# A change to a kernel

A Trainium2 kernel in raw Bass. Each change is traced through the code before it is run; then its result is given, and at the end why.

## The inputs

From the reference program:

~~~python
D_MODEL = 1024
BATCH = 1
SEQ = 512
DEPTH = 1
GRID_W = 64
CTX_LEN = 256
H_RET = 4
RET_DK = 128
RET_DV = 128
RET_W = H_RET * RET_DV
H_GDN = 4
GDN_DK = 128
GDN_DV = 128
GDN_W = H_GDN * GDN_DV
SHORT_CONV = 3
CHUNK = 128
ROPE_BASE = 10000.0
N_STATE = 2 * RET_W + 2 * GDN_W + 4 * H_GDN
N_QUERY = 2 * RET_W + 2 * GDN_W + 2 * D_MODEL
N_IN = N_STATE + N_QUERY
N_EXPERTS = 64
TOP_K = 8
N_GROUPS = 8
TOPK_GROUPS = 4
D_EXPERT = 256
D_SHARED = 256
ROUTED_SCALE = 2.5
EXPERT_BLOCK = 128
EPS = 1e-6
D_MIX = D_MODEL
CONV_CH = D_MIX // 2
CONV_WIDTH = 31
N_HEADS = 8
HEAD_DIM = (D_MIX - CONV_CH) // N_HEADS
ATTN_W = N_HEADS * HEAD_DIM
NA_ROWS = 8
NA_COLS = 16
QB_W = 16
KB_W = 32
N_EXPERTS_2 = 16
D_EXPERT_2 = 2048
EC_FACTOR = 2
N_MOD = 6
NEG_INF = -1e30
W_IN_COLS = 2 * CONV_CH + 3 * ATTN_W
_drawn_inputs = setup_inputs
def setup_inputs(seed=0):
    out = dict(first_inputs(seed))
    for name, value in second_inputs(seed + 1).items():
        if name != "x":
            out[name + "_2"] = value
    return out
def setup_inputs(seed=0):
    import zlib
    import numpy as np
    out = dict(_drawn_inputs(seed))
    spreads = {}
    factors = {'norm_mix_post': 3.65,
     'norm_ffn_post': 5.486,
     'ret_gn_w': 4.362,
     'gdn_norm_w': 4.1,
     'ctx_2': 3.268,
     'b_mod_2': 4.5,
     'norm_mix_g_2': 8.0,
     'conv_b_2': 8.0,
     'conv_ln_g_2': 8.0,
     'conv_ln_b_2': 8.0,
     'rpb_2': 8.0,
     'norm_ffn_g_2': 8.0}
    for name, (base, spread) in spreads.items():
        noise = np.random.default_rng([zlib.crc32(name.encode()), seed]).standard_normal(out[name].shape)
        drawn = base * np.exp(spread * noise) if base else spread * noise
        out[name] = jnp.asarray(drawn.astype(out[name].dtype))
    for name, factor in factors.items():
        out[name] = (out[name] * factor).astype(out[name].dtype)
    return out
~~~

## The kernel

This version passes the check below. Parts that the changes do not touch are left out, as marked.

~~~python
from contextlib import ExitStack
import concourse.bass as bass
import numpy as np
from concourse import mybir
ALU = mybir.AluOpType
ACT = mybir.ActivationFunctionType
F32 = mybir.dt.float32
I32 = mybir.dt.int32
U32 = mybir.dt.uint32
AX = mybir.AxisListType.X
EPS = 1e-6
NX, NC = 4, 2
NT = NX + NC
def mask_tables():
# ... lines 15 to 26 left out
        same = (r64 // (2 * s)) == (c64 // (2 * s))
# ... lines 28 to 54 left out
    cols, at = {}, 0
    for k, v in t.items():
        cols[k] = (at, v.shape[1])
        at += v.shape[1]
    return np.concatenate([np.asarray(v, np.float32) for v in t.values()], 1), cols
# ... lines 60 to 64 left out
    def up(self, *step):
        self.n += self.unit
        assert self.total is None or self.n <= self.table[step], (step, self.n)
        if self.total is None:
            self.table[step] = self.n
        return self.sem, self.unit
    def at(self, *step):
        return self.sem, self.table[step] if self.total is not None else 0
    def now(self):
        return self.sem, self.n
    def end(self):
        return self.sem, self.total
class Signals:
    def __init__(self, nc, ctx):
        self.nc, self.ctx, self.by = nc, ctx, {}
# ... lines 80 to 83 left out
    def dma(self, name):
        return self(name, 16)
# ... lines 86 to 93 left out
        self.arena, self.at, self.hi = arena, lo, hi
# ... lines 95 to 99 left out
def per_row(ap, n, m):
    return ap.rearrange("p (n o) -> p n o", o=1).broadcast_to([128, n, m])
def per_col(ap, n):
    return ap.rearrange("p (o m) -> p o m", o=1).broadcast_to([128, n, ap.shape[1]])
def heads(ap):
    return ap.rearrange("p (h n) -> p h n", h=4)
def hs(h):
    return slice(h * 128, (h + 1) * 128)
class Kernel:
    W = 53100
    def __init__(self, nc, ctx, I, out):
        self.nc, self.I, self.out = nc, I, out
        self.S = Signals(nc, ctx)
        self.arena = ctx.enter_context(nc.sbuf_tensor("arena", [128, self.W], F32))
        self.ps = [ctx.enter_context(nc.psum_tensor(f"b{i}", [128, 512], F32)) for i in range(8)]
        cst = Area(self.arena, 0, self.W)
        self.CT = cst(NCONST)
        self.C = {k: self.CT[:, a:a + n] for k, (a, n) in CCOLS.items()}
        self.ident = self.C["ident"]
        self.C["iota64"] = self.C["iota"][:, 0:64]
        self.X0 = cst.at
        self.X = cst(4096).rearrange("p (t d) -> p t d", t=4)
        self.R0 = cst.at
        self.G1, self.A2, self.S2, self.G2 = cst(1024), cst(1024), cst(1024), cst(1024)
        self.msb = cst(1536).rearrange("p (b n) -> p b n", b=3)
        self.small, self.small_at = cst(1024), 0
        self.base1 = cst.at
        ar = self.area(self.base1)
        self.HT = ar(8 * 768).rearrange("p (k n) -> p k n", k=8)
        self.keep1 = ar.at
        self.eps = self.tiny(1)
# ... lines 131 to 138 left out
    def area(self, lo, hi=None):
        return Area(self.arena, lo, hi or self.W)
    def tiny(self, n):
        self.small_at += n
        assert self.small_at <= 1024
        return self.small[:, self.small_at - n:self.small_at]
class Norm:
    def __init__(self, K, name, tiles, bufs, trash, ssc, dstT, banks, shared=True):
        self.shared = shared
        self.K, self.name, self.tiles, self.bufs, self.trash = K, name, tiles, bufs, trash
        self.ssc, self.dstT, self.banks = ssc, dstT, banks
        S = K.S
        self.mm, self.dve, self.act, self.pool = S("norm_mm"), S("norm_dve"), S("norm_act"), S("norm_pool")
    def bank(self, i, half):
        return self.K.ps[self.banks[(2 * i + half) % len(self.banks)]]
# ... lines 154 to 156 left out
        e.activation(self.trash, self.tiles[i][0], ACT.Square, accum_out=r).then_inc(*self.act.up(n, "sq", i))
        e.wait_ge(*self.act.at(n, "sq", i))
        e.activation(r, r, ACT.Sqrt, bias=self.K.eps, scale=1.0 / 1024).then_inc(*self.act.up(n, "rms", i))
    def scale(self, e, i):
        n, nb, r = self.name, len(self.bufs), self.ssc[:, i:i + 1]
        src, A, _, _ = self.tiles[i]
# ... lines 163 to 167 left out
        e.scalar_tensor_tensor(out=self.bufs[i % nb], in0=src, scalar=r, in1=A, op0=ALU.mult, op1=ALU.mult).then_inc(*self.dve.up(n, "scaled", i))
# ... lines 169 to 171 left out
        e.tensor_tensor(b, b, self.tiles[i][2], ALU.add).then_inc(*(self.pool if self.shared else self.dve).up(n, "row", i))
    def row(self, e, i):
        e.wait_ge(*(self.pool if self.shared else self.dve).at(self.name, "row", i))
    def transpose(self, e, i):
        n, nb, N = self.name, len(self.bufs), len(self.banks)
        self.row(e, i)
        for half in range(2):
            before = 2 * i + half - N
            if before >= 0:
                e.wait_ge(*(self.dve if self.shared and before % 2 else self.act).at(n, *self.last(before % 2), before // 2))
            for q in range(4):
                x = e.transpose(self.bank(i, half)[:, hs(q)], self.bufs[i % nb][:, hs(half * 4 + q)], self.K.ident)
            x.then_inc(*self.mm.up(n, i, half))
    def last(self, half):
        return ("out",) if self.shared or half else ("first",)
    def out_act(self, e, i):
        n, col = self.name, self.tiles[i][3]
        for half in range(1 if self.shared else 2):
            e.wait_ge(*self.mm.at(n, i, half))
            e.activation(self.dstT[:, half * 4:half * 4 + 4, col:col + 128], heads(self.bank(i, half)[:, :]),
                         ACT.Copy).then_inc(*self.act.up(n, *self.last(half), i))
    def out_dve(self, e, i):
        n, col = self.name, self.tiles[i][3]
        e.wait_ge(*self.mm.at(n, i, 1))
        e.tensor_copy(self.dstT[:, 4:8, col:col + 128], heads(self.bank(i, 1)[:, :])).then_inc(*self.dve.up(n, "out", i))
    def run_act(self, e, ready):
        for i in range(len(self.tiles)):
            ready(e, i)
            self.square(e, i)
        for i in range(len(self.tiles)):
            self.out_act(e, i)
    def run_dve(self, e):
        for i in range(len(self.tiles)):
            self.scale(e, i)
            if not self.shared:
                self.shift(e, i)
            elif i:
                self.out_dve(e, i - 1)
        if self.shared:
            self.out_dve(e, len(self.tiles) - 1)
# ... lines 212 to 214 left out
    def transposes(self, e):
        for i in range(len(self.tiles)):
            self.transpose(e, i)
# ... lines 218 to 221 left out
    def done(self, e):
        self.out(e, len(self.tiles) - 1)
class Rows:
    def __init__(self, K, name, rows, gains, banks):
        self.K, self.name, self.rows, self.gains, self.banks = K, name, rows, gains, banks
        S = K.S
        self.mm, self.dve, self.act = S("rows_mm"), S("rows_dve"), S("rows_act")
    def spread(self, e, n):
        N = len(self.banks)
        _, j, sel, _, _ = self.rows[n]
        for h in range(2):
            i = 2 * n + h
            if i >= N:
                b = (i - N) // 2
                e.wait_ge(*(self.act if self.rows[b][3] is None else self.dve).at(self.name, b, (i - N) % 2))
            g, b = (2 * j + h) % 4, (2 * j + h) // 4
            r = slice(32 * g, 32 * g + 2)
            e.matmul(self.K.ps[self.banks[i % N]][:, :], self.K.C[sel][r, :], self.K.msb[r, b, :],
                     start=True, stop=True).then_inc(*self.mm.up(self.name, n, h))
    def take_act(self, e, n):
        dst, _, _, gain, _ = self.rows[n]
        if gain is None:
            for h in range(2):
                e.wait_ge(*self.mm.at(self.name, n, h))
                e.activation(dst[:, h * 512:(h + 1) * 512], self.K.ps[self.banks[(2 * n + h) % len(self.banks)]][:, :],
                             ACT.Copy).then_inc(*self.act.up(self.name, n, h))
    def take_dve(self, e, n):
        dst, _, _, gain, plus = self.rows[n]
        if gain is not None:
            for h in range(2):
                cs = slice(h * 512, (h + 1) * 512)
                e.wait_ge(*self.mm.at(self.name, n, h))
                e.scalar_tensor_tensor(out=dst[:, cs], in0=self.K.ps[self.banks[(2 * n + h) % len(self.banks)]][:, :],
                                       scalar=plus, in1=self.gains[:, gain, cs],
                                       op0=ALU.add, op1=ALU.mult).then_inc(*self.dve.up(self.name, n, h))
    def done(self, e):
        for n, row in enumerate(self.rows):
            last = all((r[3] is None) != (row[3] is None) for r in self.rows[n + 1:])
# ... lines 260 to 340 stand in the diff
    ar = K.area(K.keep1)
    K.FM = FM = ar(12 * 772).rearrange("p (b n) -> p b n", b=12)
    K.RK = RK = ar(3072).rearrange("p (t n) -> p t n", t=6)
    K.RV = RV = ar(3072).rearrange("p (t n) -> p t n", t=6)
    K.RQ = RQ = ar(2048).rearrange("p (t n) -> p t n", t=4)
    GABf = ar(96)
    K.GAB = GABf.rearrange("p (t n) -> p t n", t=6)
    K.keep2 = ar.at
# ... lines 349 to 354 left out
    lgs = K.tiny(24)
    K.lg, K.alog, K.dtb = lgs[:, 0:8], lgs[:, 8:16], lgs[:, 16:24]
    came_w = [S.dma("win0"), S.dma("win1")]
    came_ab, came_cw, came_lg = S.dma("wab"), S.dma("convw"), S.dma("decays")
    mm, dve, act_, pool_ = S("proj_mm"), S("proj_dve"), S("proj_act"), S("proj_pool")
    K.proj_act, K.proj_dve, K.proj_pool, K.came_lg = act_, dve, pool_, came_lg
    SC = 128.0 ** -0.5
    groups = []
    for ci, (kind, b0) in enumerate((("g", 0), ("v", 4), ("q", 8)), 1):
# ... lines 364 to 370 left out
    for ci, (kind, M, tiles) in enumerate((("rk", RK, 6), ("rv", RV, 6)), 4):
        groups += [(kind, ci, M[:, t, :], t, "A") for t in range(tiles)]
    of = lambda ci: [i for i, g in enumerate(groups) if g[1] == ci]
    by = lambda i: act_ if groups[i][4] == "A" else dve
# ... lines 375 to 381 stand in the diff
        for ci in range(1, 7):
            if ci > 2:
# ... lines 384 to 391 stand in the diff
                e.wait_ge(*by(i - 8).at("out", i - 8))
            p, w = ps[i % 8], wr[ci % 2]
            if kind == "ab":
# ... lines 395 to 400 left out
            for k in range(8):
                if kind == "abT":
                    _, lo, n = where
                    r = slice(32 * (k % 4), 32 * (k % 4) + 32)
# ... lines 405 to 410 stand in the diff
            x.then_inc(*mm.up(i))
    def width(i):
        kind, where = groups[i][0], groups[i][3]
        return 96 if kind == "ab" else where[2] if kind in ("abT", "g", "v", "q") else 512
    def take_act(e, i):
        e.wait_ge(*mm.at(i))
        e.activation(groups[i][2], ps[i % 8][:, 0:width(i)], ACT.Copy,
                     scale=SC if groups[i][0] == "rk" else 1.0).then_inc(*act_.up("out", i))
    def take_dve(e, i):
# ... lines 420 to 426 stand in the diff
                    n = 772 if b < 8 else 514
                    e.wait_ge(*dve.at("conv", b))
                    e.activation(FM[:, b, 1:n - 1], cv[b % 2][:, 1:n - 1], ACT.Silu).then_inc(*act_.up("silu", b))
# ... lines 430 to 436 stand in the diff
        e.wait_ge(*came_cw.at())
        e.wait_ge(*pool_.at("pad", 3))
# ... lines 439 to 451 left out
            e.scalar_tensor_tensor(out=mid, in0=src[:, 2:n], scalar=cw[:, b, 2:3], in1=mid,
                                   op0=ALU.mult, op1=ALU.add).then_inc(*dve.up("conv", b))
# ... lines 454 to 460 stand in the diff
        K.rope_k.pool(e)
    K.wrq, K.came_wrq = wr[0], came_w[0]
    K.rope_k = Rope(K, "k", RK)
    K.rope_q = Rope(K, "q", RQ)
    return pe, dve_, act, pool, sp
class Rope:
    def __init__(self, K, name, M):
        C, S = K.C, K.S
# ... lines 469 to 474 left out
    def dve(self, e):
# ... lines 476 to 480 left out
        e.tensor_tensor(self.t1, u[2], u[1], ALU.subtract).then_inc(*v.up(n, "first"))
        e.tensor_tensor(self.t2, self.t2, u[0], ALU.add).then_inc(*v.up(n, "done"))
# ... lines 483 to 487 left out
class ModRows:
    def __init__(self, K, mring, mres):
        S, I = K.S, K.I
        self.K, self.mring = K, mring
# ... lines 492 to 496 left out
        self.came_b, self.out = S.dma("modbias"), S.dma("modout")
        self.mm, self.dve = S("modrow_mm"), S("modrow_dve")
# ... lines 499 to 505 left out
    def sp(self, e, n):
        j = n // 16
        _, bm, _, b, dst = self.blocks[j]
# ... lines 509 to 511 left out
        if n % 16 == 0:
            if j > 2:
                e.wait_ge(*self.out.at(j - 1))
            e.dma_start(dst, bm[:, b, :]).then_inc(*self.came_b.up(j))
# ... lines 516 to 528 left out
    def take(self, e, n):
        if n % 16 == 15:
# ... lines 531 to 533 left out
            e.wait_ge(*self.came_b.at(j))
# ... lines 535 to 537 left out
def by_heads(K):
    S, FM, ps = K.S, K.FM, K.ps
    ar = K.area(K.keep2)
    ar(128), ar(36)
    K.KT = KT = ar(3072).rearrange("p (h n) -> p h n", h=4)
    K.QT = QT = ar(2048).rearrange("p (h n) -> p h n", h=4)
    K.KM = KM = ar(3072).rearrange("p (t n) -> p t n", t=6)
    K.VM = VM = ar(3072).rearrange("p (t n) -> p t n", t=6)
    K.keep3 = ar.at
# ... lines 547 to 549 left out
    SC = 128.0 ** -0.5
    mm, dve, act_, pool_ = S("heads_mm"), S("heads_dve"), S("heads_act"), S("heads_pool")
    K.heads_mm, K.heads_dve, K.heads_act, K.heads_pool = mm, dve, act_, pool_
    col = lambda t: 1 + 128 * t if t < 4 else 515 + 128 * (t - 4)
# ... lines 554 to 613 left out
            e.tensor_scalar(r, r, SC, None, ALU.mult).then_inc(*dve.up("scaled", name))
# ... lines 615 to 632 left out
        for name, M, tiles, last in (("k", KM, 6, 11), ("q", GQ, 4, 15)):
# ... lines 634 to 639 left out
            e.tensor_tensor(sqs[:, 0:n * 128].rearrange("p (a d) -> p a d", d=128), m3, m3, ALU.mult).then_inc(*pool_.up("sq", name))
# ... lines 641 to 649 left out
def retention(K):
    S, C, ps = K.S, K.C, K.ps
# ... lines 652 to 660 left out
    ar = K.area(K.keep3)
    QS = [ar(512), ar(512)]
    K.keep4 = ar.at
    ra = K.area(K.R0, K.R0 + 4096)
    K.RO = RO = ra(2048).rearrange("p (t n) -> p t n", t=4)
    K.GO = ra(2048).rearrange("p (t n) -> p t n", t=4)
# ... lines 667 to 669 left out
    K.LA = LA = K.tiny(48).rearrange("p (t n) -> p t n", t=6)
    K.BE = BE = K.tiny(48).rearrange("p (t n) -> p t n", t=6)
# ... lines 672 to 674 left out
    mm, dve, act_, pool_ = S("ret_mm"), S("ret_dve"), S("ret_act"), S("ret_pool")
    K.ret = (mm, dve, act_, pool_)
    orders = ((4, 5, 0, 1, 2, 3), (5, 4, 3, 2, 1, 0))
    T = [("kt", t) for t in range(6)] + [("qt", t) for t in range(4)]
    groups = T + [("scan", s, d) for s in range(5) for d in range(2)]
    groups += [("sc", 0), ("sc", 1), ("o", 0), ("sc", 2), ("o", 1), ("sc", 3), ("o", 2), ("o", 3)]
    bank = {g: ps[i % 7] for i, g in enumerate(groups)}
# ... lines 682 to 735 left out
        e.activation(CD, lg, ACT.Exp, scale=128.0).then_inc(*act_.up("cd"))
# ... lines 737 to 745 left out
        e.activation(w1, w1, ACT.Exp, scale=-1.0).then_inc(*act_.up("exp"))
# ... lines 747 to 755 left out
        e.tensor_tensor(DT, DT, per_col(C["up"], 4), ALU.mult).then_inc(*dve.up("dt", 0))
# ... lines 757 to 825 left out
def delta_rule(K):
    S, C, ps = K.S, K.C, K.ps
# ... lines 828 to 838 left out
    rows = ModRows(K, mring, gw(512))
    mm, dve, act_, pool_ = S("gdn_mm"), S("gdn_dve"), S("gdn_act"), S("gdn_pool")
    K.gdn = (mm, dve, act_, pool_)
    K.modrows = rows
# ... lines 843 to 848 left out
    first = {}
# ... lines 850 to 852 left out
    half = lambda b: slice(64 * b, 64 * b + 64)
# ... lines 854 to 877 left out
    bank = {x: ps[i % 7] for i, x in enumerate(order)}
    before = {x: order[i - 7] for i, x in enumerate(order) if i >= 7}
# ... lines 880 to 909 left out
    def pe_small(e, n, u):
        s, d, t = units[n]
        B = sets[n % 3]
        X, XT, P, BT = B["XX"][:, 0:256], B["XX"][:, 256:512], B["A"][:, 0:256], B["BT"]
# ... lines 914 to 941 left out
    def pe_large(e, n, u):
        s, d, t = units[n]
        B = sets[n % 3]
# ... lines 945 to 1000 left out
    def act_small(e, n, kind, lv):
        s, d, t = units[n]
        B = sets[n % 3]
# ... lines 1004 to 1012 left out
    def act_large(e, n, ph):
        s, d, t = units[n]
        B = sets[n % 3]
# ... lines 1016 to 1049 left out
    def dve_small(e, n, ph):
        s, d, t = units[n]
        B = sets[n % 3]
        XX = B["XX"]
# ... lines 1054 to 1078 left out
    def dve_large(e, n, ph):
        s, d, t = units[n]
        B = sets[n % 3]
# ... lines 1082 to 1092 left out
            e.tensor_scalar(B["A"], B["ET"], 0.0, None, ALU.max).then_inc(*dve.up(n, "A"))
# ... lines 1094 to 1101 left out
                e.scalar_tensor_tensor(out=B["A"][:, hs(h)], in0=bank[n, "K"][:, hs(h)], scalar=be[:, h:h + 1], in1=B["A"][:, hs(h)],
                                       op0=ALU.mult, op1=ALU.mult).then_inc(*dve.up(n, "K"))
# ... lines 1104 to 1125 left out
                    e.tensor_copy(S_[d], p[:, :]).then_inc(*dve.up(n, "S"))
# ... lines 1127 to 1130 left out
                    e.tensor_tensor(S_[d], S_[d], p[:, :], ALU.add).then_inc(*dve.up(n, "S"))
# ... lines 1132 to 1138 left out
    def pool_small(e, n, ph):
        s, d, t = units[n]
        B = sets[n % 3]
# ... lines 1142 to 1150 left out
        if ph == 5:
            e.tensor_tensor(heads(B["bv"]), heads(VM[:, t, :]), per_row(be, 4, 128), ALU.mult).then_inc(*pool_.up(n, "bv"))
        elif ph == 7:
            e.wait_ge(*act_.at(n, "tail"))
            e.tensor_tensor(heads(B["kt"]), heads(KM[:, t, :]), per_row(B["neg"][:, 0:4], 4, 128), ALU.mult).then_inc(*pool_.up(n, "kt"))
        elif ph == 9 and t < 4:
            e.tensor_tensor(heads(B["qe"]), QT[:, :, t * 128:t * 128 + 128], heads(B["EG"]), ALU.mult).then_inc(*pool_.up(n, "qe"))
    def pool_large(e, n, ph):
        s, d, t = units[n]
        B = sets[n % 3]
        inclT, stri = ("up", "slo") if d == 0 else ("lo", "sup")
        if ph == 0:
            e.wait_ge(*act_.at(n, "A"))
            e.tensor_tensor(heads(B["A"]), heads(B["A"]), per_col(C[stri], 4), ALU.mult).then_inc(*pool_.up(n, "A"))
        elif ph == 1 and t < 4:
            e.wait_ge(*act_.at(n, "ET"))
            e.tensor_tensor(heads(B["ET"]), heads(B["ET"]), per_col(C[inclT], 4), ALU.mult).then_inc(*pool_.up(n, "ET"))
# ... lines 1168 to 1173 left out
def mixer_out(K):
    S, C, I, ps, HT, X = K.S, K.C, K.I, K.ps, K.HT, K.X
    RO, GO = K.RO, K.GO
    ar = K.area(K.keep1)
# ... lines 1178 to 1181 left out
    GT = ar(8192).rearrange("p (t n) -> p t n", t=4)
    gw2 = ar(1024)
    wr = [ar(4096) for _ in range(3)]
    cx = ar(2048).rearrange("p (t d) -> p t d", t=2)
    A1c, S1c = GT[:, 2, 1024:2048], GT[:, 3, 1024:2048]
    GZf, RGf = GZ.rearrange("p t n -> p (t n)"), RG.rearrange("p t n -> p (t n)")
    RYf, GYf = RYT.rearrange("p h n -> p (h n)"), GYT.rearrange("p h n -> p (h n)")
    K.KFc = KFc = RYf[:, 0:1024].rearrange("p (b n) -> p b n", b=4)
    K.VTc = VTc = RYf[:, 1024:2048].rearrange("p (t n) -> p t n", t=2)
    K.A1x, K.S1x = GYf[:, 0:1024], GYf[:, 1024:2048]
    cbufs = [GT[:, i, 1024:2048] for i in range(2)]
    K.ss2 = ss2 = K.tiny(20)
    K.H2T = K.area(K.base1)(4096).rearrange("p (k n) -> p k n", k=8)
    r1, r2, r3 = K.tiny(16), K.tiny(16), K.tiny(16)
    K.ssm = ssm = K.tiny(12)
# ... lines 1197 to 1200 left out
    MT = K.area(K.keep1)(4096).rearrange("p (k n) -> p k n", k=8)
    HTc = K.area(K.base1 + 4096)(2048).rearrange("p (k n) -> p k n", k=8)
    came_gnw, came_x, came_gain, came_rows = S.dma("gnw"), S.dma("xagain"), S.dma("gainsout"), S.dma("rows2")
    came_w = [S.dma(f"wout{i}") for i in range(3)]
    mm, dve, act_, pool_ = S("out_mm"), S("out_dve"), S("out_act"), S("out_pool")
# ... lines 1206 to 1212 stand in the diff
                               (K.A1x, 1, "selx", 0, 1.0)], gw2.rearrange("p (n d) -> p n d", n=1), range(4, 8))
    norm_c = Norm(K, "mix2c", [(cx[:, i, :], A1c, S1c, i * 128) for i in range(2)], cbufs, RGf[:, 0:1024],
                  ss2[:, 4:6], HTc, range(4))
    norm = Norm(K, "ffn1", [(X[:, t, :], K.A2, K.S2, t * 128) for t in range(4)],
                [GZf[:, 0:1024], GZf[:, 1024:2048], RGf[:, 1024:2048], RGf[:, 0:1024]], RGf[:, 0:1024],
                ssm[:, 4:8], K.H2T, (0, 1, 2, 3, 6, 7, 4, 5))
    K.norm2, K.rows_first2 = norm, rows2
    came_cx, came_gain2, K.came_h2 = S.dma("cx2"), S.dma("gains2"), S.dma("h2rows")
# ... lines 1221 to 1224 left out
    groups += [("mt", t, h) for t in range(4) for h in range(2)]
    bank = {g: ps[i % 8] for i, g in enumerate(groups)}
# ... lines 1227 to 1235 left out
    def sp(e):
# ... lines 1237 to 1239 left out
        for n in range(10):
            if n == 9:
                e.wait_ge(*mm.at("go", 3, 1))
# ... lines 1243 to 1255 stand in the diff
        rows.done(e)
        all_of(e, K.modrows.out)
        e.dma_start(K.msb, K.modd).then_inc(*came_rows.up())
        for t in range(4):
            if t == 3:
                e.wait_ge(*mm.at("wo", 3, 0))
                e.dma_start(wr[2], I["w_in_2"][4]).then_inc(*came_w[2].up("v"))
            e.wait_ge(*norm.pool.at("ffn1", "row", t))
            e.dma_start(K.h2d[t * 128:(t + 1) * 128, :], norm.bufs[t]).then_inc(*kept.up(t))
    def pe(e):
        all_of(e, *K.gdn[1:])
        all_of(e, K.modrows.dve)
        for i, g in enumerate(groups):
            if i >= 8:
                evacuated(e, groups[i - 8])
            p = bank[g]
            if g[0] == "gate":
                _, n, t = g
                if t == 0:
                    e.wait_ge(*came_w[n % 3].at(n))
# ... lines 1276 to 1285 left out
            elif g[0] in ("ro", "go"):
                kind, t, c = g
                if (t, c) == (0, 0):
                    n = 6 if kind == "ro" else 7
                    e.wait_ge(*came_w[n % 3].at(n))
                    e.wait_ge(*act_.at("gyt", 2))
                    e.wait_ge(*dve.at("gyt", 3))
                w = heads(wr[0 if kind == "ro" else 1])
# ... lines 1294 to 1296 left out
            else:
                _, t, half = g
                e.wait_ge(*dve.at("merged", t, 1))
                for q in range(4):
                    x = e.transpose(p[:, hs(q)], GT[:, t, hs(half * 4 + q)], K.ident)
# ... lines 1302 to 1311 stand in the diff
        wo(e, 1)
        e.wait_ge(*act_.at("wo", 0, 1))
# ... lines 1314 to 1316 left out
        wo(e, 2)
        e.wait_ge(*act_.at("wo", 1, 1))
# ... lines 1319 to 1321 left out
        wo(e, 3)
# ... lines 1323 to 1326 left out
        e.wait_ge(*act_.at("wo", 3, 1))
        e.wait_ge(*act_.at("k", 1))
        rows2.spread(e, 2)
        rows2.spread(e, 3)
        e.wait_ge(*rows2.dve.at("block2", 3, 1))
        norm.transpose(e, 2)
# ... lines 1333 to 1340 stand in the diff
                x = e.matmul(ps[2 * t + c][:, :], MT[:, k, hs(t)], w[:, k, :], start=(k == 0), stop=(k == 7))
            x.then_inc(*mm.up("wo", t, c))
    def context(e, kind, i):
        p = ps[(4, 5, 0, 1)[i] if kind == "k" else 2 + i]
        if i == 0:
            e.wait_ge(*came_w[1 if kind == "k" else 2].at(kind))
        if (kind, i) == ("k", 0):
            e.wait_ge(*act_.at("wo", 2, 1))
# ... lines 1349 to 1361 left out
    def act(e):
        all_of(e, *K.gdn)
        for n in range(6):
            for t in range(4):
                e.wait_ge(*mm.at("gate", n, t))
                dst = (RG, GZ)[n][:, t, :] if n < 2 else GT[:, t, (n - 2) * 512:(n - 1) * 512]
                e.activation(dst, bank["gate", n, t][:, :], ACT.Silu if n < 2 else ACT.Sigmoid).then_inc(*act_.up("gate", n, t))
            if n == 1:
                e.wait_ge(*dve.at("sums"))
                e.activation(r2, r2, ACT.Sqrt, bias=K.eps, scale=1.0 / 128).then_inc(*act_.up("sqrt", 2))
                e.activation(r3, r3, ACT.Sqrt, bias=K.eps, scale=1.0 / 128).then_inc(*act_.up("sqrt", 3))
        for kind, dst in (("ryt", RYT), ("gyt", GYT)):
            for t in (0, 2):
                e.wait_ge(*mm.at(kind, t))
                e.activation(dst[:, :, hs(t)], heads(bank[kind, t][:, :]), ACT.Copy).then_inc(*act_.up(kind, t))
        for t in range(4):
            e.wait_ge(*mm.at("mt", t, 0))
            e.activation(MT[:, 0:4, hs(t)], heads(bank["mt", t, 0][:, :]), ACT.Copy).then_inc(*act_.up("mt", t, 0))
        for n in range(4):
            rows.take_act(e, n)
        e.wait_ge(*came_cx.at("block2"))
        norm_c.square(e, 0)
        norm_c.square(e, 1)
        for t in range(4):
            O = GT[:, t, 0:1024]
            for c in range(2):
                e.wait_ge(*mm.at("wo", t, c))
                e.activation(O[:, c * 512:(c + 1) * 512], ps[2 * t + c][:, :], ACT.Copy).then_inc(*act_.up("wo", t, c))
            e.wait_ge(*act_.now())
            e.wait_ge(*norm.act.now())
            e.activation(RGf[:, 0:1024], O, ACT.Square, accum_out=ssm[:, t:t + 1]).then_inc(*act_.up("sq", t))
            e.wait_ge(*act_.now())
            e.activation(ssm[:, t:t + 1], ssm[:, t:t + 1], ACT.Sqrt, bias=K.eps, scale=1.0 / 1024).then_inc(*act_.up("rms", t))
# ... lines 1395 to 1422 left out
    def dve_(e):
# ... lines 1424 to 1451 left out
        for t in range(4):
            for c in range(2):
                for kind, at in (("ro", 0), ("go", 1024)):
                    cs = slice(at + c * 512, at + (c + 1) * 512)
                    e.wait_ge(*mm.at(kind, t, c))
                    e.tensor_tensor(GT[:, t, cs], GT[:, t, cs], bank[kind, t, c][:, :], ALU.mult).then_inc(*dve.up(kind, t, c))
                cs = slice(c * 512, (c + 1) * 512)
# ... lines 1459 to 1515 left out
def experts(K):
# ... lines 1517 to 1543 left out
    cols = ar(8)
# ... lines 1545 to 2074 left out
def combine(K):
    S, ps, X = K.S, K.ps, K.X
# ... lines 2077 to 2080 left out
    trash, trash2 = late(1024), late(1024)
# ... lines 2082 to 2146 left out
def projections2(K):
    S, I, ps, HT = K.S, K.I, K.ps, K.HT
# ... lines 2149 to 2160 left out
    came_w = [S.dma("win2_0"), S.dma("win2_1"), S.dma("win2_2")]
# ... lines 2162 to 2258 left out
def attention(K):
# ... lines 2260 to 2344 left out
    def spread(e, n):
        e.wait_ge(*dve.at("p", n))
        if n:
            copied(e, n - 1)
        for part in range(3):
            for k in range(4):
                j = part * 4 + k
                x = e.transpose(ps[3 + part][:, hs(k)], SB[n % 2][:, j // 6, hs(j % 6)], K.ident)
            x.then_inc(*mm.up("spread", n, part))
# ... lines 2354 to 2381 left out
    def act(e):
        all_of(e, *K.proj2)
        for n in range(20):
            if n < 16:
# ... lines 2386 to 2390 left out
                for i in range(2):
                    j = 2 * n + i
                    e.activation(SB[n % 2][:, i, :], SB[n % 2][:, i, :], ACT.Exp, bias=mx[:, j:j + 1],
                                 accum_out=mx2[:, j:j + 1]).then_inc(*act_.up("exp", n, i))
# ... lines 2395 to 2456 left out
def mixer_out2(K):
    S, ps, X = K.S, K.ps, K.X
    YAT, YCT, YM, wo = K.YAT, K.YCT, K.YM, K.wo
# ... lines 2460 to 2474 left out
    def bank(g):
        return g[1] if g[0] == "yct" else 5 + (2 * g[1] + g[2]) % 3
# ... lines 2477 to 2523 left out
    def dve_(e):
# ... lines 2525 to 2529 left out
        for g in groups[4:]:
            _, t, c = g
            cs = slice(c * 512, (c + 1) * 512)
# ... lines 2533 to 2547 left out
def experts2(K):
    S, C, I, ps, X = K.S, K.C, K.I, K.ps, K.X
# ... lines 2550 to 2565 left out
    gfin, G2h, tokens = ar(1024), ar(512), K.msb.rearrange("p b n -> p (b n)")[:, 0:512]
# ... lines 2567 to 2590 left out
    def sp(e):
        all_of(e, *K.att)
        e.dma_start(K.wrt2, I["w_rt_2"].rearrange("p k n -> p (k n)")).then_inc(*K.came_wr2.up())
        for i, (kind, n, q, *part) in enumerate(pieces):
# ... lines 2595 to 2610 left out
            cs = slice(part[0] * 2048, part[0] * 2048 + 2048) if part else slice(0, 4096)
# ... lines 2612 to 2740 left out
    def dve_(e):
# ... lines 2742 to 2770 left out
        for n in range(17):
# ... lines 2772 to 2787 left out
            if n < 16:
                for c in range(2):
                    e.wait_ge(*mm.at("hidT", n, c))
                    e.tensor_copy(HT2[n % 2][:, c * 4:c * 4 + 4, :], heads(ps[5][:, :])).then_inc(*dve.up("hidT", n, c))
# ... lines 2792 to 2805 left out
    def final(e, t):
        r = ss2[:, 12 + t:13 + t]
        e.wait_ge(*act_.at("rms", t))
        e.reciprocal(r, r).then_inc(*dve.up("rms", t))
        e.wait_ge(*dve.now())
        e.wait_ge(*came_gf.end())
        e.scalar_tensor_tensor(out=X[:, t, :], in0=X[:, t, :], scalar=r, in1=gfin, op0=ALU.mult, op1=ALU.mult).then_inc(*dve.up("final", t))
    def pool(e):
        opened(e)
        e.wait_ge(*norm.pool.at("ffn2", "row", 3))
# ... lines 2816 to 2820 left out
        e.wait_ge(*dve.at("pairs"))
        for q in range(8):
            if q >= 2:
                e.wait_ge(*mm.at("tokens", q - 2, 1))
            e.indirect_dma_start(XG[q % 2], None, K.h2d, off(IDP.bitcast(U32)[:, q:q + 1])).then_inc(*came_xg[q % 2].up(q))
    return pe, dve_, act, pool, sp
def build(nc, I, out):
    ctx = ExitStack()
# ... lines 2829 to 2857 left out
def layouts(i):
    f = lambda k: np.asarray(i[k])
    A = {"consts": CONSTS}
    A["x"], A["ctx"] = f("x")[0], f("ctx")[0]
    col = lambda v: v.reshape(8, 128).T
    A["cT"] = np.stack([col(f("c")[0]), col(f("c_ctx"))], 2)
    def mod_weights(w):
        return w.reshape(8, 128, 3, 4, 2, 256).transpose(2, 0, 1, 4, 3, 5).reshape(3, 8, 128, 2048)
    A["w_mod"] = mod_weights(f("w_mod")[0])
    def mod_rows(b):
        o = np.zeros((128, 3, 512), np.float32)
        for j in range(12):
# ... lines 2870 to 2875 stand in the diff
    kp = lambda m: m.reshape(8, 128, -1).transpose(1, 0, 2)
    at = [0, 512, 1024, 1536, 2064, 3088, 2576, 3600, 4112, 4624, 5136, 5648]
    A["w_in"] = np.stack([kp(w[:, a:a + 512]) for a in at])
# ... lines 2879 to 2883 left out
    A["convw"] = np.stack([b.T for b in blocks], 1)
    A["small"] = rows(f("ret_log_decay")[0].reshape(8), f("gdn_a_log")[0].reshape(8),
                      f("gdn_dt_bias")[0].reshape(8)).reshape(128, 24)
    A["gnw"] = rows(np.concatenate([f("ret_gn_w")[0], f("gdn_norm_w")[0]])).reshape(128, 1024)
    kq = lambda m: m.reshape(-1, 128, m.shape[1]).transpose(1, 0, 2)
    A["w_ro"], A["w_go"] = (kq(f(n)[0]).reshape(128, 4096) for n in ("w_ret_out", "w_gdn_out"))
    wo = kq(f("w_o")[0])
    A["w_o"] = np.stack([wo[:, :, :512], wo[:, :, 512:]]).reshape(2, 128, 4096)
# ... lines 2892 to 2918 left out
    wo = kq(f("w_out_2")[0])
# ... lines 2920 to 2935 left out
~~~

## The check

Each version is built for the chip and then run in the instruction-level simulator with its race detector on. The run must end, and the outputs must be finite and agree with the reference within bounds. A version can fail by a data race, a semaphore race, a deadlock, NaN or inf, wrong values, a read of memory that it has not written, or a refusal by the build. The simulator fills memory that was never written with NaN and refuses most reads of bytes that still belong to an earlier tile.

## Change 1, to the kernel above

~~~diff
--- before.py
+++ after.py
@@ -260,81 +260,121 @@
             if last:
                 e.wait_ge(*(self.act if row[3] is None else self.dve).at(self.name, n, 1))
 def first_rows(K):
-    S, C, I, ps, msb = K.S, K.C, K.I, K.ps, K.msb
-    ar = K.area(K.keep1)
-    A1x, S1x, A1c, S1c = ar(1024), ar(1024), ar(1024), ar(1024)
-    cx = ar(2048).rearrange("p (t d) -> p t d", t=2)
-    gains = ar(1024).rearrange("p (n d) -> p n d", n=1)
-    ring = [ar(6144) for _ in range(3)]
-    ss = K.tiny(6)
-    piece = lambda k: ring[k // 3][:, (k % 3) * 2048:(k % 3 + 1) * 2048]
+    S, C, I, ps, msb, HT = K.S, K.C, K.I, K.ps, K.msb, K.HT
+    rows_at = K.area(K.R0, K.R0 + 4096)
+    hb, trash = [rows_at(1024) for _ in range(3)], rows_at(1024)
+    low, high = K.area(K.keep1, K.keep1 + 17716), K.area(K.keep1 + 27708)
+    cx = high(2048).rearrange("p (t d) -> p t d", t=2)
+    ring = [low(2048) for _ in range(7)] + [high(2048)]
+    ss, modcol, mods, scales = K.tiny(6), K.tiny(24), K.tiny(32), K.tiny(16)
     came_w = [S.dma(f"modw{k}") for k in range(8)]
     came_c, came_c2, came_b, came_const = S.dma("cvec"), S.dma("cvec2"), S.dma("modb"), S.dma("consts")
-    came_gain, came_x, came_cx = S.dma("gains"), S.dma("x"), S.dma("cx")
+    came_t = [S.dma("x"), S.dma("gains"), S.dma("cx")]
     mm, dve, act_ = S("first_mm"), S("first_dve"), S("first_act")
-    rows = Rows(K, "first", [(S1c, 0, "selc", None, 0.0), (A1c, 1, "selc", 0, 1.0),
-                             (S1x, 0, "selx", None, 0.0), (A1x, 1, "selx", 0, 1.0)], gains, range(3, 8))
-    hb = [ring[0][:, i * 1024:(i + 1) * 1024] for i in range(3)]
-    norm = Norm(K, "mix1", [(K.X[:, i, :], A1x, S1x, i * 128) if i < 4 else (cx[:, i - 4, :], A1c, S1c, i * 128)
-                            for i in range(6)], hb, ring[1][:, 0:1024], ss, K.HT, range(8), shared=False)
-    K.norm1, K.first_mm = norm, mm
+    tiles = [K.X[:, i, :] for i in range(4)] + [cx[:, i, :] for i in range(2)]
+    K.first = dve
+    x_rows = I["x"].rearrange("(t p) d -> p t d", p=128)
+    pairs = lambda ap: ap.rearrange("p (n o) -> p n o", o=2)
+    def bank(i, half):
+        return ps[2 + (2 * i + half) % 6]
     def sp(e):
         e.dma_start(K.scT[0], I["cT"]).then_inc(*came_c.up())
+        e.dma_start(K.X[:, 0:2, :], x_rows[:, 0:2, :]).then_inc(*came_t[0].up("x", 0))
+        e.dma_start(K.CT, I["consts"]).then_inc(*came_const.up())
         e.dma_start(K.scT[1], I["cT_2"]).then_inc(*came_c2.up())
-        e.dma_start(msb[:, 0, :], I["bmod"][:, 0, :]).then_inc(*came_b.up("first"))
         for k in range(0, 8, 2):
-            e.dma_start(piece(k), I["w_mod"][0, k]).then_inc(*came_w[k].up())
-        e.dma_start(K.CT, I["consts"]).then_inc(*came_const.up())
-        e.dma_start(cx, I["ctx"].rearrange("(t p) d -> p t d", p=128)).then_inc(*came_cx.up("first"))
+            e.dma_start(ring[k], I["w_mod"][0, k]).then_inc(*came_w[k].up())
     def act(e):
+        e.dma_start(K.X[:, 2:4, :], x_rows[:, 2:4, :]).then_inc(*came_t[1].up("x", 1))
+        e.dma_start(cx, I["ctx"].rearrange("(t p) d -> p t d", p=128)).then_inc(*came_t[2].up("x", 2))
+        e.dma_start(modcol, I["modcol"]).then_inc(*came_b.up("first"))
         for k in range(1, 8, 2):
-            e.dma_start(piece(k), I["w_mod"][0, k]).then_inc(*came_w[k].up())
-        e.dma_start(gains, I["gains"][:, 0:1, :]).then_inc(*came_gain.up("first"))
-        e.dma_start(K.X, I["x"].rearrange("(t p) d -> p t d", p=128)).then_inc(*came_x.up("first"))
+            e.dma_start(ring[k], I["w_mod"][0, k]).then_inc(*came_w[k].up())
         e.wait_ge(*came_c.at())
         e.activation(K.scT[0], K.scT[0], ACT.Silu).then_inc(*act_.up("silu", 0))
         e.wait_ge(*came_c2.at())
         e.activation(K.scT[1], K.scT[1], ACT.Silu).then_inc(*act_.up("silu", 1))
-        for n in range(4):
-            rows.take_act(e, n)
-        def ready(e, i):
-            if i == 0:
-                e.wait_ge(*came_x.at("first"))
-                e.wait_ge(*mm.at("rows"))
-                e.wait_ge(*dve.at("eps"))
-            if i == 4:
-                e.wait_ge(*came_cx.at("first"))
-        norm.run_act(e, ready)
+        e.wait_ge(*dve.at("eps"))
+        for i in range(6):
+            r = ss[:, i:i + 1]
+            e.wait_ge(*came_t[i // 2].at("x", i // 2))
+            e.wait_ge(*act_.now())
+            e.activation(trash, tiles[i], ACT.Square, accum_out=r).then_inc(*act_.up("sq", i))
+            e.wait_ge(*act_.at("sq", i))
+            e.activation(r, r, ACT.Sqrt, bias=K.eps, scale=1.0 / 1024).then_inc(*act_.up("rms", i))
+            if i:
+                out_act(e, i - 1)
+        out_act(e, 5)
+        e.wait_ge(*mm.at("rows"))
+        for g in (2, 3):
+            r = slice(32 * g, 32 * g + 2)
+            e.activation(msb[r, 0, :], ps[0][r, :], ACT.Copy).then_inc(*act_.up("row", g))
+    def out_act(e, i):
+        e.wait_ge(*mm.at("T", i, 0))
+        e.activation(HT[:, 0:4, i * 128:i * 128 + 128], heads(bank(i, 0)[:, :]), ACT.Copy).then_inc(*act_.up("out", i))
+    def out_dve(e, i):
+        e.wait_ge(*mm.at("T", i, 1))
+        e.tensor_copy(HT[:, 4:8, i * 128:i * 128 + 128], heads(bank(i, 1)[:, :])).then_inc(*dve.up("out", i))
     def dve_(e):
         e.memset(K.eps, EPS).then_inc(*dve.up("eps"))
+        for i in range(6):
+            r = ss[:, i:i + 1]
+            e.wait_ge(*act_.at("rms", i))
+            e.reciprocal(r, r).then_inc(*dve.up("rms", i))
+            e.wait_ge(*dve.at("rms", i))
+            if i >= 3:
+                e.wait_ge(*mm.at("T", i - 3, 1))
+            e.tensor_scalar(hb[i % 3], tiles[i], r, None, ALU.mult).then_inc(*dve.up("scaled", i))
+            if i:
+                out_dve(e, i - 1)
+        out_dve(e, 5)
+        e.wait_ge(*mm.at("rows"))
+        for g in (0, 1):
+            r = slice(32 * g, 32 * g + 2)
+            e.tensor_copy(msb[r, 0, :], ps[0][r, :]).then_inc(*dve.up("row", g))
         e.wait_ge(*came_b.at("first"))
-        e.wait_ge(*mm.at("rows"))
+        e.wait_ge(*mm.at("columns"))
         for g in range(4):
-            r = slice(32 * g, 32 * g + 2)
-            e.tensor_tensor(msb[r, 0, :], ps[0][r, :], msb[r, 0, :], ALU.add).then_inc(*dve.up("row", g))
-        e.wait_ge(*came_gain.at("first"))
-        for n in range(4):
-            rows.take_dve(e, n)
-        e.wait_ge(*came_cx.at("first"))
-        rows.done(e)
-        norm.run_dve(e)
+            e.tensor_tensor(pairs(mods[:, 8 * g:8 * g + 8]), pairs(ps[1 + g][:, 0:8]), per_row(modcol[:, 4 * g:4 * g + 4], 4, 2),
+                            ALU.add).then_inc(*dve.up("mods", g))
+        e.wait_ge(*dve.at("mods", 3))
+        e.scalar_tensor_tensor(out=pairs(scales), in0=pairs(mods[:, 16:32]), scalar=1.0, in1=per_row(modcol[:, 16:24], 8, 2),
+                               op0=ALU.add, op1=ALU.mult).then_inc(*dve.up("scales"))
+        e.wait_ge(*dve.at("scales"))
+        e.wait_ge(*act_.at("out", 5))
+        for c, cols in enumerate((slice(0, 512), slice(512, 768))):
+            for k in range(8):
+                at = 2 * k + c
+                e.tensor_scalar(HT[:, k, cols], HT[:, k, cols], scales[:, at:at + 1], mods[:, at:at + 1],
+                                ALU.mult, ALU.add).then_inc(*dve.up("tokens", c, k))
     def pool(e):
-        rows.done(e)
+        e.wait_ge(*dve.at("scales"))
     def pe(e):
+        e.wait_ge(*came_const.at())
+        for i in range(6):
+            e.wait_ge(*dve.at("scaled", i))
+            for half in range(2):
+                if i >= 3:
+                    e.wait_ge(*(dve if half else act_).at("out", i - 3))
+                for q in range(4):
+                    x = e.transpose(bank(i, half)[:, hs(q)], hb[i % 3][:, hs(half * 4 + q)], K.ident)
+                x.then_inc(*mm.up("T", i, half))
         e.wait_ge(*act_.at("silu", 0))
         for k in range(8):
             e.wait_ge(*came_w[k].at())
-            quarters = piece(k).rearrange("p (f g y) -> p g f y", f=2, g=4)
+            quarters = ring[k].rearrange("p (f g y) -> p g f y", f=2, g=4)
             for g in range(4):
                 x = e.matmul(ps[0][32 * g:32 * g + 2, :].rearrange("p (f y) -> p f y", f=2), K.scT[0][:, k, :],
                              quarters[:, g], start=(k == 0), stop=(k == 7), skip_group_check=True)
         x.then_inc(*mm.up("rows"))
-        e.wait_ge(*came_const.at())
-        e.wait_ge(*dve.at("row", 3))
-        for n in range(4):
-            rows.spread(e, n)
-        rows.done(e)
-        norm.transposes(e)
+        for g in range(4):
+            r = slice(32 * g, 32 * g + 2)
+            e.wait_ge(*(dve if g < 2 else act_).at("row", g))
+            if g:
+                e.wait_ge(*(dve if g == 2 else act_).at("out", 3 + g // 3))
+            for q in range(4):
+                x = e.matmul(ps[1 + g][:, 2 * q:2 * q + 2], msb[r, 0, hs(q)], K.ident[r, 32 * g:32 * g + 2], start=True, stop=True)
+        x.then_inc(*mm.up("columns"))
     return pe, dve_, act, pool, sp
 def projections(K):
     S, C, I, ps, HT = K.S, K.C, K.I, K.ps, K.HT
@@ -375,7 +415,6 @@
     parts = [i for i, g in enumerate(groups) if g[0] == "abT"]
     chunk = {1: 2, 2: 3, 3: 5, 4: 0, 5: 1, 6: 4}
     def sp(e):
-        e.wait_ge(*K.first_mm.at("rows"))
         e.dma_start(wab, I["w_ab"]).then_inc(*came_ab.up())
         e.dma_start(cw, I["convw"]).then_inc(*came_cw.up())
         e.dma_start(lgs, I["small"]).then_inc(*came_lg.up())
@@ -384,8 +423,9 @@
                 e.wait_ge(*mm.at(of(ci - 2)[-1]))
             e.dma_start(wr[ci % 2], I["w_in"][chunk[ci]].rearrange("p (k n) -> p k n", k=8)).then_inc(*came_w[ci % 2].up(ci))
     def pe(e):
-        K.norm1.done(e)
         for i, (kind, ci, dst, where, _) in enumerate(groups):
+            if i == 1:
+                e.wait_ge(*K.first.at("tokens", 1, 7))
             if i == of(ci)[0]:
                 e.wait_ge(*(came_w[ci % 2].at(ci) if ci else came_ab.at()))
             if i >= 8:
@@ -405,6 +445,8 @@
                     x = e.matmul(p[r, 0:n], wab[:, k, :], HT[:, k, lo:lo + n], start=(k < 4), stop=(k >= 4), skip_group_check=True)
                 elif kind in "gvq":
                     f, lo, n = where
+                    if i == 0:
+                        e.wait_ge(*K.first.at("tokens", 0, k))
                     x = e.matmul(p[:, 0:n], w[:, k, hs(f)], HT[:, k, lo:lo + n], start=(k == 0), stop=(k == 7))
                 else:
                     x = e.matmul(p[:, :], HT[:, k, hs(where)], w[:, k, :], start=(k == 0), stop=(k == 7))
@@ -420,7 +462,7 @@
         e.wait_ge(*mm.at(i))
         e.tensor_copy(groups[i][2], ps[i % 8][:, 0:width(i)]).then_inc(*dve.up("out", i))
     def act(e):
-        K.norm1.done(e)
+        e.wait_ge(*K.first.at("tokens", 1, 7))
         for i, g in enumerate(groups):
             if g[1] == 4 and i == of(4)[0]:
                 for b in range(12):
@@ -430,7 +472,7 @@
             if g[4] == "A":
                 take_act(e, i)
     def dve_(e):
-        K.norm1.done(e)
+        e.wait_ge(*K.first.at("tokens", 1, 7))
         for i, g in enumerate(groups):
             if g[1] < 4 and g[4] == "V":
                 take_dve(e, i)
@@ -454,7 +496,7 @@
         e.wait_ge(*act_.at("out", of(4)[-1]))
         K.rope_k.dve(e)
     def pool(e):
-        K.norm1.done(e)
+        e.wait_ge(*K.first.at("tokens", 1, 7))
         for n, c in enumerate((0, 513, 514, 771)):
             e.memset(FM[:, :, c:c + 1], 0.0).then_inc(*pool_.up("pad", n))
         e.wait_ge(*act_.at("out", of(4)[-1]))
@@ -1206,7 +1248,7 @@
     K.mix = (mm, dve, act_, pool_)
     K.came_rows = came_rows
     chunks = [I["w_in"][c] for c in range(6, 12)] + [I["w_ro"], I["w_go"], I["w_o"][0], I["w_o"][1]]
-    gains = GT[:, :, 1024:2048]
+    gains = K.area(K.base1)(4096).rearrange("p (t n) -> p t n", t=4)
     rows = Rows(K, "out", [(K.G1, 2, "selx", 1, 0.0), (K.S2, 3, "selx", None, 0.0), (K.A2, 4, "selx", 2, 1.0),
                            (K.G2, 5, "selx", 3, 0.0)], gains, range(3, 8))
     rows2 = Rows(K, "block2", [(S1c, 0, "selc", None, 0.0), (A1c, 1, "selc", 0, 1.0), (K.S1x, 0, "selx", None, 0.0),
@@ -1243,13 +1285,13 @@
             elif n >= 3:
                 e.wait_ge(*mm.at("gate", n - 3, 3))
             e.dma_start(wr[n % 3], chunks[n]).then_inc(*came_w[n % 3].up(n))
+            if n == 8:
+                e.dma_start(gains, I["gains"]).then_inc(*came_gain.up("out"))
             if n == 4:
                 e.wait_ge(*dve.at("sums"))
                 e.dma_start(X, I["x"].rearrange("(t p) d -> p t d", p=128)).then_inc(*came_x.up("again"))
                 e.dma_start(cx, I["ctx_2"].rearrange("(t p) d -> p t d", p=128)).then_inc(*came_cx.up("block2"))
         e.dma_start(wr[1], I["w_in_2"][3]).then_inc(*came_w[1].up("k"))
-        e.wait_ge(*mm.at("mt", 3, 1))
-        e.dma_start(gains, I["gains"]).then_inc(*came_gain.up("out"))
         e.wait_ge(*pool_.at("gy", 1))
         e.wait_ge(*dve.at("ry", 1))
         e.dma_start(gw2, I["gains_2"][:, 0, :]).then_inc(*came_gain2.up("first"))
@@ -1302,10 +1344,13 @@
             x.then_inc(*mm.up(*g))
         e.wait_ge(*act_.at("mt", 3, 0))
         e.wait_ge(*dve.at("mt", 3, 1))
-        for n in range(4):
-            rows.spread(e, n)
+        rows.spread(e, 0)
+        rows.spread(e, 1)
+        wo(e, 0, (0,))
+        rows.spread(e, 2)
+        rows.spread(e, 3)
+        wo(e, 0, (1,))
         rows.done(e)
-        wo(e, 0)
         e.wait_ge(*came_rows.at())
         rows2.spread(e, 0)
         rows2.spread(e, 1)
@@ -1333,8 +1378,8 @@
         for t in range(2):
             context(e, "v", t)
         norm.transpose(e, 3)
-    def wo(e, t):
-        for c in range(2):
+    def wo(e, t, cs=(0, 1)):
+        for c in cs:
             e.wait_ge(*came_w[(8 + c) % 3].at(8 + c))
             w = wr[(8 + c) % 3].rearrange("p (k n) -> p k n", k=8)
             for k in range(8):
@@ -2870,6 +2915,8 @@
             o[32 * (j % 4):32 * (j % 4) + 2, j // 4] = b[j * 512:(j + 1) * 512]
         return o
     A["bmod"] = mod_rows(f("b_mod")[0])
+    b = f("b_mod")[0]
+    A["modcol"] = np.concatenate([col(b[0:1024]), col(b[1024:2048]), col(f("norm_mix_pre")[0])], 1)
     rows = lambda *v: np.ascontiguousarray(np.broadcast_to(np.stack(v)[None], (128, len(v), v[0].shape[0])))
     A["gains"] = rows(f("norm_mix_pre")[0], f("norm_mix_post")[0], f("norm_ffn_pre")[0], f("norm_ffn_post")[0])
     w = f("w_in")[0]
~~~

### Trace

1. The hunks, in order.
 - `first_rows`: `Rows`/`Norm` are replaced by inline code. Rows are scaled by 1/rms, transposed through banks 2–7 into `HT`, and `HT` is modulated in place. Modulation becomes columns (`modcol`, `mods`, `scales`). `hb` and `trash` move to R0, the weight ring to `low`/`high`.
 - `projections`: `sp` loses the `first_mm` wait. PE waits `tokens` per k for group 0 and on `("tokens", 1, 7)` at group 1. `act`, `dve_` and `pool` wait on the latter.
 - `mixer_out`: `gains` moves from `GT` to base1, its DMA to n == 8, and the `mt` wait goes. `wo(e, 0)` is split among `rows.spread` calls.
 - `layouts`: `modcol` is added.

2. Space in `first_rows`. R0 gives 3 × 1024 + 1024 = 4096, exactly `K.area(K.R0, K.R0 + 4096)`. `low` uses 7 × 2048 = 14336 of 17716. `high` ends at keep1 + 27708 + 4096 = 31804. The printed `mixer_out` buffers from `GT` on total 23552, and four lines of buffers precede them. The constant width and the tiny total cannot be formed from printed lines; growth is 72 tiny columns.

3. Does the unguarded `sp` in `projections` overwrite live bytes? FM 9264 + RK 3072 + RV 3072 + RQ 2048 + GAB 96 gives keep2 = 17552, and `by_heads` skips 128 + 36, ending at 17716, the bound of `low`. `cw` fits those sizes, and it and `wab` are taken to lie above the ring's 14336. The `wr` lines are left out; two 4096 buffers fit the gap 17716..27708 that the change keeps free. From `ci > 2`, `sp` waits on PE groups, which follow `tokens`. No printed line shows an overlap.

4. Norm loop, i = 0, 3, 5. ACT waits `came_t[i // 2]`, then `act_.now()`, which orders `trash`; `sq` is awaited before Sqrt. DVE waits `rms`, then its own reciprocal. For i = 3, `hb[0]` is rewritten only after `mm.at("T", 0, 1)`. PE at i = 3 uses banks 2 and 3 again after ACT `out 0` and DVE `out 0`; i = 5 uses 6 and 7 after `out 2`. Cycle? ACT issues `rms i` before `out_act(i-1)`, and DVE issues `scaled i` before `out_dve(i-1)`, so PE always gets its input. It runs through.

5. Row sums. In `ps[0]`, partitions 32g and 32g+1 hold modulation columns 512g..512g+511 for x and ctx. DVE copies quadrants 0 and 1 while ACT copies 2 and 3 of the same bank. Is that a collision? The Trainium skill's PSUM page states that two engines in different quadrants of one bank run clean. PE goes back to bank 0 only in group 0, after `tokens`, hence after both copies.

6. Columns. `e.matmul(ps[1 + g][:, 2 * q:2 * q + 2], msb[r, 0, hs(q)], K.ident[r, 32 * g:32 * g + 2]` contracts two partitions starting at 32g on both operands. Output [p, 2q+c] is the modulation of feature 512(g%2) + 128q + p. Each row tile g has its own bank 1..4, so the row-tile bank rule is kept. Bank reuse: g=1 is bank 2, last user i=3 half 0, awaited as ACT `out 3`. g=2 is bank 3, i=3 half 1, DVE `out 3`. g=3 is bank 4, i=4 half 0, ACT `out` 3 + 3//3 = 4. All match. Each matmul has start and stop over its own columns and accumulates nothing, so cleared bits do no harm.

7. Indices of the columns. `mods[:, 8g+2q+c]` with k = 4(g%2)+q: shift sits at 2k+c, scale at 16+2k+c. `modcol[:, 4g:4g+4]` is shift bias for g = 0, 1 and scale bias for g = 2, 3, because the concatenation is 8 + 8 + 8. `scales` = (scale + 1) × gain from columns 16..23. `at = 2 * k + c` agrees, and `HT[p, k]` is feature 128k + p, as `col` gives. The DVE add has one PSUM input. Biases, once DMAed into `msb`, now enter here only.

8. In-place modulation. DVE waits `dve.at("scales")`, which covers its own earlier `out` writes, and `act_.at("out", 5)` for the ACT half. c = 0 covers 0:512, c = 1 covers 512:768. Can group 0 on PE read unmodulated columns? It waits `tokens 0,k` before each matmul; the list starts with kind "g", but its `lo` is on a left-out line. With n ≤ 512 and x first, only 0:512 is read. Group 1 on waits for all. DVE then writes 512:768, disjoint.

9. FM, RK and RV overlay the ring. Their writers wait `tokens 1,7`, which follows `columns`, which follows the last ring matmul. Closed. `modcol`, `x` and `cx` have one DMA each on their own semaphores, each awaited at 16. Removed names `K.norm1` and `K.first_mm` have no other printed user.

10. `gains` at base1. HT is 6144 wide there; the gates read it. At n = 8 `sp` has passed `mm.at("gate", 5, 3)`, the last gate, before issuing the DMA. H2T shares these bytes: its first writes need `norm.transpose` on PE, after `rows.done(e)`, which awaits DVE row 3, the last reader of `gains`. HTc starts at base1 + 4096, disjoint; MT at base1 + 6144.

11. The removed `mt` wait. The next `sp` DMA is `gw2`, outside GT and still behind `gy` and `ry`. A1c and S1c in GT are written after `rows2.spread`, behind every `mt` transpose on PE.

12. Split `wo`. `wo(e, 0, (0,))` writes bank 0 and `(1,)` bank 1; rows use banks 3..7. All `mt` banks are evacuated by the two waits before. Spread i = 5 waits row 0, taken by DVE once `gains` has come; that DMA waits on nothing later than gate 5. ACT runs `take_act` before the `wo` copies, and nothing in `take_act` needs them. No cycle.

13. The riskiest access is the early reuse of base1 by `gains`, closed by gate 5,3 in front and `rows.done` behind; next is bank 0 shared by quadrant. What remains open is placement in unprinted lines. No fault follows from the printed code, so the forecast is that the version ends with right values.

Verdict before the run: it passes the check (chance of passing: 80 in 100).

### Result

The version passed the check. It also gave the right result on a Trainium2 chip.

## Why change 1 passed

A near version failed with a data race:

~~~text
PsumBankConflict: PSUM bank conflict (core 0): PE WRITE(b1) and the earlier PE WRITE(b1) both use PSUM bank 1, partitions 0-31, and nothing orders them: the earlier instruction is PE instruction #84 and engine PE is only synchronized with PE instructions through #80. PSUM collision: two Tensor Engine matmuls from different row tiles (stationary operands at SBUF partitions 0 and 32, tiling mode 32x128) write the same PSUM bank quadrant (partitions 0-127 and 0-127) without ordering. The PE array runs different row tiles of one tiling mode concurrently; on trn2 this is NRT error 1004 (PSUM_COLLISION) at 4 or more fp32 columns per matmul and silently wrong sums at 1-2 columns.
[cut]
~~~

From that version to this one:

~~~diff
--- before.py
+++ after.py
@@ -335,6 +335,8 @@
         e.wait_ge(*came_b.at("first"))
         e.wait_ge(*mm.at("columns"))
-        e.tensor_tensor(pairs(mods), pairs(ps[1][:, 0:32]), per_row(modcol[:, 0:16], 16, 2), ALU.add).then_inc(*dve.up("mods"))
-        e.wait_ge(*dve.at("mods"))
+        for g in range(4):
+            e.tensor_tensor(pairs(mods[:, 8 * g:8 * g + 8]), pairs(ps[1 + g][:, 0:8]), per_row(modcol[:, 4 * g:4 * g + 4], 4, 2),
+                            ALU.add).then_inc(*dve.up("mods", g))
+        e.wait_ge(*dve.at("mods", 3))
         e.scalar_tensor_tensor(out=pairs(scales), in0=pairs(mods[:, 16:32]), scalar=1.0, in1=per_row(modcol[:, 16:24], 8, 2),
                                op0=ALU.add, op1=ALU.mult).then_inc(*dve.up("scales"))
@@ -369,7 +371,8 @@
             r = slice(32 * g, 32 * g + 2)
             e.wait_ge(*(dve if g < 2 else act_).at("row", g))
+            if g:
+                e.wait_ge(*(dve if g == 2 else act_).at("out", 3 + g // 3))
             for q in range(4):
-                at = 2 * (4 * g + q)
-                x = e.matmul(ps[1][:, at:at + 2], msb[r, 0, hs(q)], K.ident[r, 32 * g:32 * g + 2], start=True, stop=True)
+                x = e.matmul(ps[1 + g][:, 2 * q:2 * q + 2], msb[r, 0, hs(q)], K.ident[r, 32 * g:32 * g + 2], start=True, stop=True)
         x.then_inc(*mm.up("columns"))
     return pe, dve_, act, pool, sp
~~~

The near version broke at the column step. Its sixteen stationary operands `msb[r, 0, hs(q)]` start at partitions 0, 32, 64 and 96, four at each, so they fall in four row tiles of the PE array. Each output spans partitions 0-127.

The rule comes from the message and from the Trainium skill's PSUM page: matmuls from different row tiles may not write one bank quadrant at the same time, and software must prevent it. `ps[1 + g]` gives each row tile its own bank, 1 to 4.

The near version wrote all sixteen two-column results to `ps[1][:, at:at + 2]`. Its message names bank 1 and operands at partitions 0 and 32, so g = 0 against g = 1. The wait on `"row"` orders PE behind the copies into `msb`, not behind its own earlier column matmuls. Disjoint columns do not help: at two columns the message gives silently wrong sums.

Banks 2, 3 and 4 had held transposes, so the added `e.wait_ge(*(dve if g == 2 else act_).at("out", 3 + g // 3))` waits for ACT `out 3`, DVE `out 3` and ACT `out 4`, the last readers. DVE then reads the four banks one by one, after `columns`. The version also gave the right result on the chip.

The trace in hindsight. Step 6 decided it: it gave each row tile its own bank and recounted the reuse waits correctly.

Step 9 is false in "`modcol`, `x` and `cx` have one DMA each": X comes by two DMAs, `K.X[:, 0:2, :]` on `came_t[0]` and `K.X[:, 2:4, :]` on `came_t[1]`, each awaited through `came_t[i // 2]`. The conclusion stands.

Step 3 placed `wab`, `cw` and `wr` by guess, since their lines are left out. Step 8 assumed the left-out `lo` and `n`, and step 2 could not form the space total. The pass settles these doubts: the build found space, and no race or wrong value appeared.

To carry over. When small matmuls of one tiling mode contract over operands at partitions 0, 32, 64 and 96 and their outputs share a quadrant's partitions, check that each row tile writes its own PSUM bank or is ordered behind the others, and that each newly used bank waits for its last reader.
